# A change to a kernel

A Trainium2 kernel in Tile. Each change is traced through the code before it is run; then its result is given, and at the end why.

## The inputs

From the reference program:

~~~python
D_MODEL = 1024
BATCH = 1
SEQ = 512
DEPTH = 1
CHUNK = 64
N_HEADS = 16
N_KV_HEADS = 4
HEAD_DIM = 64
WINDOW = 128
WINDOW_CHUNKS = WINDOW // CHUNK
N_BUCKETS = 32
MAX_DISTANCE = 128
LRU_WIDTH = D_MODEL
LRU_BLOCKS = 16
LRU_BLOCK = LRU_WIDTH // LRU_BLOCKS
CONV_WIDTH = 4
LRU_C = 8.0
D_FF = 2816
RMS_EPS = 1e-6
Q_W = N_HEADS * HEAD_DIM
KV_W = N_KV_HEADS * HEAD_DIM
IN_W = Q_W + 2 * KV_W + 2 * LRU_WIDTH
N_BRANCHES = 2
NEG_INF = -1e30
kernel_name = "hybrid_rglru_swa_sink_macaron"
_drawn_inputs = setup_inputs
def setup_inputs(seed: int = 0) -> dict:
    key = jax.random.key(seed)
    ks = jax.random.split(key, 32)
    f32 = jnp.float32
    L, D = DEPTH, D_MODEL
    def nrm(k, shape, scale):
        return jax.random.normal(k, shape, f32) * scale
    def gain(k):
        return 1.0 + 0.05 * jax.random.normal(k, (L, D), f32)
    a0 = jax.random.uniform(ks[10], (L, LRU_WIDTH), f32, 0.9, 0.999)
    return {
        "x": jax.random.normal(ks[0], (BATCH, SEQ, D), f32),
        "ffn1_pre_g": gain(ks[1]),
        "ffn1_w1": nrm(ks[2], (L, D, D_FF), D ** -0.5),
        "ffn1_w3": nrm(ks[3], (L, D, D_FF), D ** -0.5),
        "ffn1_w2": nrm(ks[4], (L, D_FF, D), D_FF ** -0.5),
        "ffn1_post_g": gain(ks[5]),
        "mix_pre_g": gain(ks[6]),
        "w_in": nrm(ks[7], (L, D, IN_W), D ** -0.5),
        "conv_w": nrm(ks[8], (L, CONV_WIDTH, LRU_WIDTH), CONV_WIDTH ** -0.5),
        "conv_b": nrm(ks[9], (L, LRU_WIDTH), 0.02),
        "rg_a_w": nrm(ks[11], (L, LRU_BLOCKS, LRU_BLOCK, LRU_BLOCK), LRU_BLOCK ** -0.5),
        "rg_a_b": nrm(ks[12], (L, LRU_WIDTH), 0.1),
        "rg_x_w": nrm(ks[13], (L, LRU_BLOCKS, LRU_BLOCK, LRU_BLOCK), LRU_BLOCK ** -0.5),
        "rg_x_b": nrm(ks[14], (L, LRU_WIDTH), 0.1),
        "lru_lambda": jnp.log(a0) - jnp.log1p(-a0),
        "w_lru_out": nrm(ks[15], (L, LRU_WIDTH, D), LRU_WIDTH ** -0.5),
        "attn_sinks": nrm(ks[16], (L, N_HEADS), 0.5),
        "rel_bias": nrm(ks[17], (N_BUCKETS, N_HEADS), 0.5),
        "w_attn_out": nrm(ks[18], (L, Q_W, D), Q_W ** -0.5),
        "w_gate": nrm(ks[19], (L, D, N_BRANCHES * D), D ** -0.5),
        "b_gate": nrm(ks[20], (L, N_BRANCHES * D), 0.1),
        "w_o": nrm(ks[21], (L, D, D), D ** -0.5),
        "mix_post_g": gain(ks[22]),
        "ffn2_pre_g": gain(ks[23]),
        "ffn2_w1": nrm(ks[24], (L, D, D_FF), D ** -0.5),
        "ffn2_w3": nrm(ks[25], (L, D, D_FF), D ** -0.5),
        "ffn2_w2": nrm(ks[26], (L, D_FF, D), D_FF ** -0.5),
        "ffn2_post_g": gain(ks[27]),
    }
def setup_inputs(seed=0):
    import zlib
    import numpy as np
    out = dict(_drawn_inputs(seed))
    spreads = {}
    factors = {'rg_a_b': 3.773, 'attn_sinks': 8.0, 'ffn2_post_g': 3.935}
    for name, (base, spread) in spreads.items():
        noise = np.random.default_rng([zlib.crc32(name.encode()), seed]).standard_normal(out[name].shape)
        drawn = base * np.exp(spread * noise) if base else spread * noise
        out[name] = __import__('jax').numpy.asarray(drawn.astype(out[name].dtype))
    for name, factor in factors.items():
        out[name] = (out[name] * factor).astype(out[name].dtype)
    return out
~~~

## The kernel

This version passes the check below. Parts that the changes do not touch are left out, as marked.

~~~python
from contextlib import ExitStack
import numpy as np
import concourse.bass as bass
import concourse.tile as tile
from concourse import mybir
from concourse._compat import with_exitstack
from concourse.masks import make_identity
F32 = mybir.dt.float32
F32R = mybir.dt.float32r
AF = mybir.ActivationFunctionType
ALU = mybir.AluOpType
P = 128
SEQ = 512
D = 1024
KT = D // P
D_FF = 2816
FT = D_FF // P
NT = SEQ // P
N_HEADS = 16
# ... lines 20 to 22 left out
EPS = 1e-6
# ... lines 24 to 40 left out
def hybrid_layer(ctx: ExitStack, tc: tile.TileContext, a: dict, out: bass.AP):
    nc = tc.nc
    act, dve, pool, pe, sp = nc.scalar, nc.vector, nc.gpsimd, nc.tensor, nc.sync
    cp = ctx.enter_context(tc.tile_pool(name="cp", bufs=1))
# ... lines 45 to 48 left out
    def slot(shape, dt=F32, name="s"):
        uid[0] += 1
        return sb.tile(shape, dt, tag="slot", name=f"{name}_{uid[0]}")
    def bank(name="ps"):
        uid[0] += 1
        return pp.tile([P, 512], F32, tag="ps", name=f"{name}_{uid[0]}")
    def small(w, name="m", bufs=4):
        uid[0] += 1
        return sm.tile([P, w], F32, tag=f"sm{w}", name=f"{name}_{uid[0]}", bufs={1: 11, 4: 12}.get(w, bufs))
    def f32(ap):
        return ap.bitcast(F32)
# ... lines 60 to 65 left out
    veps = cp.tile([P, NT], F32, name="veps")
    cp.tile([P, 168], F32, name="gap")
    sm.tile([P, 240], F32, name="gap2", bufs=1)
    uT = cp.tile([P, 2, KT, SEQ], F32R, name="uT")
    h = {}
    h_scr = tc.dram_tile([NT, P, D], F32, name="h_scr")
    def h_load(src):
        for t in range(NT):
# ... lines 74 to 81 stand in the diff
            order.extend([(na, i), (nb, i)])
        for i in range(n, FT, 2):
# ... lines 84 to 90 stand in the diff
    order += [("wq", 0), ("wq", 1)]
    paired.update(range(len(order), len(order) + 8))
    order += [("xg", i) for i in range(8)]
    att_units = [("wq", 2), ("lru", 0), ("wq", 3), ("lru", 1), ("wq", 4), ("wq", 5), ("lru", 2), ("lru", 3)]
    att_units += [("wq", 6), ("lru", 4), ("wq", 7), ("lru", 5), ("lru", 6), ("lru", 7)]
    att_units += [("wg", i) for i in range(8, WGP)]
    order += att_units
    paired.update(range(len(order), len(order) + 16 - WGP))
    order += [("wg", i) for i in range(WGP, 16)]
# ... lines 100 to 106 stand in the diff
    def dma_one(k):
        if k not in loaded:
            nm, i = order[k]
            raws[k] = slot([P, D], name=f"raw_{nm}{i}")
            sp.dma_start(out=raws[k], in_=a[nm][i * P : (i + 1) * P, :])
            loaded.add(k)
    def dma_to(n):
        while st["dma"] < min(n, len(order)):
            dma_one(st["dma"])
            st["dma"] += 1
    def split_dma(r, src, shape=(P, D), hi=None):
        lo = slot(list(shape), F32R, name="wlo")
        if hi is None:
            hi = slot(list(shape), F32R, name="whi")
            act.activation(hi, r, AF.Copy)
        act.activation(lo, r, AF.Copy, scale=-1.0)
        pool.dma_start(out=lo, in_=src, accum_op=ALU.add)
        return hi, lo
    def split_to(n):
        while st["split"] < min(n, len(order)) and st["split"] not in paired:
            k = st["split"]
            dma_to(k + 1)
            r = raws.pop(k)
            if order[k] in BY_DMA:
                nm, i = order[k]
                pairs[k] = split_dma(r, a[nm][i * P : (i + 1) * P, :])
            else:
                hi = slot([P, D], F32R, name="whi")
                lo = slot([P, D], F32R, name="wlo")
                if order[k] in BY_POOL:
                    pool.tensor_copy(hi, r)
                else:
                    act.activation(hi, r, AF.Copy)
                dve.tensor_tensor(out=lo, in0=r, in1=f32(hi), op=ALU.subtract)
                pairs[k] = (hi, lo)
            st["split"] += 1
    def get(nm, i, ahead=2, rawahead=3):
        k = st["get"]
        assert order[k] == (nm, i), (order[k], nm, i)
        dma_to(k + 1 + ahead)
        split_to(k + 1 + ahead)
        dma_to(st["split"] + rawahead)
        st["get"] += 1
        return pairs.pop(k)
    due = []
    now = [0]
    def later(n, fn, rank=1):
        uid[0] += 1
        due.append((now[0] + n, rank, uid[0], fn))
    def point(flush=False):
        now[0] += 1
        while True:
            first = min((d[0] for d in due), default=None)
            if first is None or (first > now[0] and not flush):
                return
            item = min(d for d in due if d[0] == first) if flush else min((d for d in due if d[0] <= now[0]), key=lambda d: d[1:])
            due.remove(item)
            item[3]()
    def split2(hi, lo, src):
        act.activation(hi, src, AF.Copy)
        dve.tensor_tensor(out=lo, in0=src, in1=f32(hi), op=ALU.subtract)
    def mm_feat(ps, w, c0=0, c1=SEQ, xh=None, xl=None, ks=range(KT)):
# ... lines 169 to 178 left out
    def unit(nm, i, **kw):
        w = get(nm, i)
        ps = bank("f")
        mm_feat(ps, w, **kw)
        return ps
    def mm_tok(acc, x, t, w, first, last, ns=(0, 1)):
        wh, wl = w
        c = slice(t * P, (t + 1) * P)
        for n in ns:
            s = slice(n * 512, (n + 1) * 512)
            pe.matmul(acc[n], x[:, 0, c], wh[:, s], start=first, stop=False)
            pe.matmul(acc[n], x[:, 0, c], wl[:, s], start=False, stop=False)
            pe.matmul(acc[n], x[:, 1, c], wh[:, s], start=False, stop=last)
    NEWT = -0.5 * D**0.5
    class Rstd2:
        def first(self, ss, eps=D * EPS):
            self.b, self.v, self.r, self.e, self.r2 = (small(1, x) for x in ("b", "v", "r", "e", "r2"))
            dve.tensor_scalar(out=self.b, in0=ss[:, 0:1], scalar1=eps, scalar2=None, op0=ALU.add)
        def root(self, ss):
            act.activation(self.r, ss[:, 1:2], AF.Abs_reciprocal_sqrt, bias=self.b)
            dve.tensor_scalar(out=self.v, in0=ss[:, 1:2], scalar1=self.b, scalar2=None, op0=ALU.add)
        def value(self):
            dve.tensor_scalar(out=self.e, in0=self.r, scalar1=self.v, scalar2=self.r, op0=ALU.mult, op1=ALU.mult)
            dve.tensor_scalar(out=self.r2, in0=self.e, scalar1=-3.0, scalar2=self.r, op0=ALU.add, op1=ALU.mult)
            return self.r2
    def rstd4(s4):
        v, r, e, r2 = (small(NT, x) for x in ("v", "r", "e", "r2"))
        dve.tensor_scalar(out=v, in0=s4, scalar1=D * EPS, scalar2=None, op0=ALU.add)
# ... lines 207 to 209 left out
        dve.scalar_tensor_tensor(out=r2, in0=e, scalar=-3.0, in1=r, op0=ALU.add, op1=ALU.mult)
        dve.tensor_scalar(out=veps, in0=v, scalar1=EPS, scalar2=None, op0=ALU.mult)
        return r2
    def bcast(name):
        t = slot([P, D], name=f"bc_{name}")
# ... lines 215 to 226 stand in the diff
            if n:
                rs.root(ss)
            else:
                rs.first(ss, eps)
        r = rs.value()
        if mid:
            mid()
        if last:
            cs = [slice(0, 512), slice(512, 768), slice(768, D)]
        for n, c in enumerate(cs):
# ... lines 237 to 243 stand in the diff
        rs = Rstd2()
        def half(n, c):
            act.activation(junk[:, c], h[t][:, c], AF.Square, accum_out=ss[:, n : n + 1])
# ... lines 247 to 253 stand in the diff
        rs.root(ss)
        r = rs.value()
        dve.scalar_tensor_tensor(out=hg[:, :512], in0=ht[:, :512], scalar=r, in1=gpre[:, :512], op0=ALU.mult, op1=ALU.mult)
        act.activation(hg[:, 512:], hg[:, 512:], AF.Copy, scale=r)
        return hg
    def transpose_mm(hg):
        banks = []
        for half in range(2):
            ps = bank("tr")
            for k in range(4):
                kk = half * 4 + k
                pe.transpose(ps[:, k * P : (k + 1) * P], hg[:, kk * P : (kk + 1) * P], ident)
            banks.append(ps)
        return banks
    def transpose_out(banks, t, xf=None, parts=(0, 1)):
        c = slice(t * P, (t + 1) * P)
        for half, ps in enumerate(banks):
            ks = slice(half * 4, half * 4 + 4)
            v = ps.rearrange("p (k c) -> p k c", k=4)
            if 0 in parts:
                act.activation(uT[:, 0, ks, c], v, AF.Copy)
            if 1 in parts:
                dve.tensor_tensor(out=uT[:, 1, ks, c], in0=v, in1=f32(uT[:, 0, ks, c]), op=ALU.subtract)
        if xf:
            transpose_xf(banks, t, xf)
    def transpose_xf(banks, t, xf, halves=(0, 1)):
        for half in halves:
# ... lines 281 to 287 stand in the diff
        def accs(t):
# ... lines 289 to 314 stand in the diff
        gpost = bcast(gpost_name)
        gpre = bcast(gpre_name) if gpre_name else None
        if gpre_name:
            pool.tensor_scalar(out=gpre, in0=gpre, scalar1=NEWT, scalar2=None, op0=ALU.mult)
        us, trs = {}, {}
        ep = lambda t: D * EPS if eps is None else eps[:, t : t + 1]
        split_to(st["get"] + len(first))
        dma_to(st["split"] + 2)
        for t in range(NT):
            for ns in ((0,), (1,)):
                for k in range(F, n):
                    mm_tok(accs(t), xs[k], t, w[k], k == 0, k == n - 1, ns)
            if not gpre_name:
# ... lines 328 to 334 stand in the diff
            if t >= 1:
# ... lines 336 to 342 stand in the diff
            return
        t = NT - 1
        ws, bs = [], []
        def start(ks=range(KT)):
            i = len(bs)
            ws.append(get(*first[i], ahead=len(first) - 1 - i, rawahead=2))
            bs.append(bank("f"))
            if i < len(first) - 1:
                mm_feat(bs[i], ws[i], 0, 256, ks=ks)
        def between():
            transpose_out(trs[t - 1], t - 1, parts=(0,))
            transpose_xf(trs[t - 2], t - 2, xf, (0,))
# ... lines 355 to 361 stand in the diff
        start(range(1))
        trs[t] = transpose_mm(us[t])
        transpose_out(trs[t], t)
        transpose_xf(trs[t - 1], t - 1, xf)
        transpose_xf(trs[t], t, xf)
        if then:
            then()
        k0, k1 = range(KT // 2), range(KT // 2, KT)
        mm_feat(bs[2], ws[2], 0, 256, ks=k0[1:])
        start()
        get_ahead()
        mm_feat(bs[0], ws[0], 256, 512)
        mm_feat(bs[1], ws[1], 256, 512)
        mm_feat(bs[2], ws[2], 256, 512, ks=k0)
        mm_feat(bs[2], ws[2], ks=k1)
        mm_feat(bs[3], ws[3])
        return bs
# ... lines 379 to 402 stand in the diff
        for k in range(4):
            s = slice(k * P, (k + 1) * P)
            xh, xl = x(0, k), x(1, k)
            first = k == 0 and not more
            pe.matmul(ps, wh[:, s], xh, start=first, stop=False, skip_group_check=True)
            pe.matmul(ps, wl[:, s], xh, start=False, stop=False, skip_group_check=True)
            pe.matmul(ps, wh[:, s], xl, start=False, stop=k == 3, skip_group_check=True)
        if mark:
# ... lines 411 to 424 stand in the diff
            self.ready.add((m, i))
            k = self.k0 + 2 * m
            if i == 0:
                if k not in loaded or k + 1 not in loaded:
                    self.raws(m)
                s12, s34 = slot([P, 2 * QH], name="S12"), slot([P, 2 * QH], name="S34")
                self.w[m] = {"r": (raws.pop(k), raws.pop(k + 1)), "s": (s12, s34)}
            W = self.w[m]
            (ra, rb), (s12, s34) = W["r"], W["s"]
            a11, a12, a21, a22 = ra[:, :QH], ra[:, QH:], rb[:, :QH], rb[:, QH:]
            def both(src, w=2 * QH):
                hi = slot([P, w], F32R, name="whi")
                lo = slot([P, w], F32R, name="wlo")
                split2(hi, lo, src)
                return hi, lo
            def halves(p, a, b):
                W[a] = p[0][:, :QH], p[1][:, :QH]
                W[b] = p[0][:, QH:], p[1][:, QH:]
            def sums34(e):
                e.tensor_tensor(out=s34[:, QH:], in0=a12, in1=s12[:, QH:], op=ALU.subtract)
                e.tensor_tensor(out=s34[:, :QH], in0=a11, in1=a21, op=ALU.subtract)
            if i == 0:
                e = eng or pool
                e.tensor_tensor(out=s12[:, :QH], in0=a21, in1=a22, op=ALU.add)
                e.tensor_tensor(out=s12[:, QH:], in0=s12[:, :QH], in1=a11, op=ALU.subtract)
                if self.R is None:
                    sums34(e)
            elif i == 1:
                halves(both(ra), "a11", "a12")
            elif i == 2:
                if self.R is not None:
                    sums34(dve)
                halves(both(s12), "s1", "s2")
            elif i == 3:
                halves(both(s34), "s3", "s4")
            elif i == 4:
                t = slot([P, 2, QH], F32R, name="w22")
                split2(t[:, 0, :], t[:, 1, :], a22)
                W["a22"] = t[:, 0, :], t[:, 1, :]
            if all((m, x) in self.ready for x in range(5)):
                del W["r"], W["s"]
        def run(self, tail, hooks={}):
# ... lines 467 to 469 left out
            last = silu = lambda: None
            for n, (nm, f) in enumerate(self.jobs):
                W = self.w.pop(n)
                first = nm == self.na
                tmp = slot([P, 4, 256], name="ct")
                q1, q5, u, v = (tmp[:, i, :] for i in range(4))
# ... lines 476 to 478 left out
                bu, bx, bc = (bank("c")[:, :256] for _ in range(3))
# ... lines 480 to 494 left out
                if n == len(self.jobs) - 1:
# ... lines 496 to 498 left out
                self.prep(n + 1, 2)
                def c11():
                    mm_s(W["a12"], X["b21"], bc)
                    del W["a11"], W["a12"]
                    dve.tensor_tensor(out=c[:, 0, :256], in0=bc, in1=q1, op=ALU.add)
                if n < len(self.jobs) - 1:
                    c11()
                mm_s(W["s4"], X["b22"], bx, True)
                dve.tensor_tensor(out=c[:, 0, 256:], in0=bx, in1=u, op=ALU.add)
                self.prep(n + 1, 3)
                silu()
                silu = lambda: None
                mm_s(W["s3"], X["t3"], bu, True)
                del W["s3"], W["s4"]
                act.activation(v, bu, AF.Copy)
                dve.tensor_tensor(out=c[:, 1, 256:], in0=v, in1=q5, op=ALU.add)
                if n == len(self.jobs) - 1:
                    tail()
# ... lines 517 to 524 stand in the diff
                def last(W=W, bu=bu, c=c, f=f, first=first):
                    mm_s(W.pop("a22"), X["t4"], bu, True)
                    if first and self.R is not None:
                        act.activation(c[:, 1, :256], bu, AF.Copy)
                        dve.tensor_tensor(out=c, in0=c, in1=self.R, op=ALU.mult)
                        return lambda: act.activation(c, c, AF.Silu)
                    if first:
                        act.activation(c[:, 1, :256], bu, AF.Silu)
                        act.activation(c[:, 0, :], c[:, 0, :], AF.Silu)
# ... lines 534 to 541 stand in the diff
            X, end = self.X, len(self.jobs) - 1
            assert st["get"] == st["split"] == self.k0, (st, self.k0)
            st["get"] = st["split"] = self.k0 + 2 * len(self.jobs)
            self.raws(2)
            last = mult = parts = lambda: None
            gelu = lambda v: act.activation(v, v, AF.Gelu_apprx_tanh)
            for n, (nm, f) in enumerate(self.jobs):
                W = self.w.pop(n)
                tmp = slot([P, 4, 256], name="ct")
                q1, q5, u, v = (tmp[:, i, :] for i in range(4))
                c = slot([P, 2, SEQ], name="cc")
                bu, bx, bc = (bank("c")[:, :256] for _ in range(3))
                mm_s(W["a11"], X["b11"], bu)
                act.activation(q1, bu, AF.Copy)
                mm_s(W["s1"], X["t1"], bx)
                act.activation(q5, bx, AF.Copy)
                self.prep(n + 1, 1)
                between(n)
                last()
                mm_s(W["s2"], X["t2"], bu, True)
                act.activation(u, bu, AF.Copy)
                mult()
                self.prep(n + 1, 2)
# ... lines 565 to 585 left out
                def last(W=W, bu=bu, c=c):
# ... lines 587 to 599 left out
    class GatePairs(Pairs):
        def run(self, gz, bias, tail):
# ... lines 602 to 604 left out
            last = lambda: None
            for n, (nm, f) in enumerate(self.jobs):
                W = self.w[n]
                tmp = slot([P, 4, 256], name="ct")
                q1, q5, u, v = (tmp[:, i, :] for i in range(4))
                c = gz[f // 2] = slot([P, 2, SEQ], name="g")
                bu, bx, bc = (bank("c")[:, :256] for _ in range(3))
# ... lines 612 to 645 left out
                def last(W=W, bu=bu, c=c, gate=gate):
# ... lines 647 to 658 left out
    def load_w(u, kp):
        nm, i = order[u]
        c = slice(kp * 2 * P, (kp + 1) * 2 * P)
        sp.dma_start(out=raw3[u][:, c], in_=a[nm][i * P : (i + 1) * P, c])
    warm = slot([P, 256], F32R, name="warm")
    pool.memset(f32(warm), 0.0)
    psw = bank("w")
    for _ in range(WARM):
# ... lines 667 to 673 left out
    sp.dma_start(out=vec, in_=a["vec"])
    for kp in range(KT // 2):
# ... lines 676 to 678 left out
            load_x(2 * kp)
        load_w(1, kp)
        load_w(2, kp)
        if kp:
# ... lines 683 to 689 stand in the diff
    dma_to(NS + 3)
    dma_one(pairs_a.k0)
    dma_one(pairs_a.k0 + 1)
    make_identity(nc, ident)
    ones = slot([P, P], F32R, name="ones")
    pool.memset(f32(ones), 1.0)
    ps = [bank("f") for _ in range(NS)]
    def split_first(u, kp):
        c = slice(kp * 2 * P, (kp + 1) * 2 * P)
        hi, lo = pair3[u]
        split2(hi[:, c], lo[:, c], raw3[u][:, c])
    for k in range(KT):
# ... lines 702 to 705 left out
        act.activation(uT[:, 0, k, :], xk, AF.Copy, scale=g)
        dve.scalar_tensor_tensor(out=uT[:, 1, k, :], in0=xk, scalar=g, in1=f32(uT[:, 0, k, :]), op0=ALU.mult, op1=ALU.subtract)
# ... lines 708 to 710 left out
        s_ = slice(k * P, (k + 1) * P)
        for (hi, lo), p_ in zip(pair3, ps):
# ... lines 713 to 718 left out
    def scaled(k):
        for th in range(2):
            act.activation(xg[k // 4, th][:, k % 4, :], xts[k // 2][:, k % 2, th * 256 : th * 256 + 256], AF.Copy,
                           scale=vec[:, V_G1 + k : V_G1 + k + 1])
# ... lines 723 to 756 left out
    def bias_parts():
        t, u = oh
        n = NREL + 1
        hi, lo = u[:, n : n + N_HEADS], u[:, n + N_HEADS :]
# ... lines 761 to 763 left out
    def bias_rows():
        pse = bank("e")
        hi, lo, u = oh
# ... lines 767 to 799 left out
    def uview(hh, th):
        return lambda e, k: uT[:, e, 4 * hh + k, th * 256 : th * 256 + 256]
    def pair_view(p):
        return lambda e, k: p[e][:, k, :]
    def to_slots(src):
        p = slot([P, 4, 256], F32R, name="Xh"), slot([P, 4, 256], F32R, name="Xl")
        split2(p[0], p[1], src)
        return pair_view(p)
    def to_uT(src, hh, th):
        v = [uT[:, e, 4 * hh : 4 * hh + 4, th * 256 : th * 256 + 256] for e in range(2)]
        split2(v[0], v[1], src)
        return uview(hh, th)
    def single(nm, i, ahead):
        w = get(nm, i, ahead=ahead)
        ps.append(bank("f"))
        mm_feat(ps[-1], w)
    gates = {}
    def gate(f):
        gates[f] = slot([P, 2, SEQ], name="sw")
# ... lines 819 to 825 stand in the diff
        if f not in kept:
            kept[f] = slot([P, 2, SEQ], name="kept")
        act.activation(kept[f][:, i, :], ps[u], AF.Copy)
    def gate_kept(f):
        t = kept[f]
        dve.tensor_tensor(out=t[:, 0, :], in0=t[:, 0, :], in1=Rb[:, 0, :], op=ALU.mult)
# ... lines 832 to 839 stand in the diff
        (1, lambda: t_sum(0)), (1, lambda: t_split(0)), (2, lambda: t_sum(1)),
        (3, lambda: P_(0, 0, dve)), (3, lambda: t_split(1)), (3, squares), (4, root),
        (5, lambda: P_(0, 1)), (5, lambda: t_sum(2)), (6, factor), (6, lambda: gate(0)), (7, lambda: swiglu(0)), (6, lambda: dma_to(pairs_a.k0 + 4)),
        (7, lambda: t_sum(3)), (7, lambda: t_split(2)), (8, lambda: P_(0, 2)), (7, lambda: gate(1)), (8, lambda: swiglu(1)),
        (9, lambda: P_(0, 3)), (9, lambda: P_(0, 4)), (10, lambda: t_split(3)), (10, lambda: P_(1, 0, dve)),
        *((2 * u - 3, lambda u=u: keep(u)) for u in range(2 * NG, 2 * NC1 - 1)),
    ):
        later(n, fn)
    for k in range(4):
        scaled(k)
    split_to(NS + 2)
    for k in range(4, KT):
        scaled(k)
    xts.clear()
    for u, ahead in zip(order[NS : 2 * NC1], [1] * (2 * NC1 - NS - 1) + [0]):
        single(*u, ahead)
    point(True)
    xg.clear()
    tg.clear()
# ... lines 859 to 868 stand in the diff
        later(3, lambda f=f: swiglu_kept(f))
# ... lines 870 to 877 stand in the diff
            v = a[nm].rearrange("(i two) p q -> two p i q", two=2)
            for par, c in enumerate(cs):
                pool.dma_start(out=r[64 * par : 64 * par + 64, :, c : c + 64], in_=v[par])
        hi = slot([P, KT, P], F32R, name="rghi")
        lo = slot([P, KT, P], F32R, name="rglo")
        act.activation(hi, r, AF.Copy)
        dve.tensor_tensor(out=lo, in0=r, in1=f32(hi), op=ALU.subtract)
        return hi, lo
# ... lines 886 to 890 left out
    def conv(ps, i):
        s0 = slot([P, 2, SEQ], name="xc_t")
        lru[i] = s0
        xc = s0[:, 0, :]
        act.activation(xc, ps, AF.Identity, scale=vcol(V_CW, 24 + i), bias=vcol(V_CB, i))
        for sh in (1, 2, 3):
            dve.scalar_tensor_tensor(
                out=xc[:, sh:], in0=ps[:, : SEQ - sh], scalar=vcol(V_CW, 8 * (3 - sh) + i),
                in1=xc[:, sh:], op0=ALU.mult, op1=ALU.add)
    def rg_gates(i):
# ... lines 901 to 903 left out
        xs = slot([P, 2, SEQ], F32R, name="xcs")
# ... lines 905 to 919 left out
        two = (rg_wait.pop(i - 1), me)
# ... lines 921 to 932 left out
        act.activation(e, t, AF.Exp, scale=cneg[:, i : i + 1], bias=cneg[:, i : i + 1])
        act.activation(t, t, AF.Tanh, scale=chalf[:, i : i + 1], bias=chalf[:, i : i + 1])
# ... lines 935 to 941 left out
        act.activation(t, t, AF.Sqrt, scale=0.25)
# ... lines 943 to 966 left out
    for n, (key, o_) in enumerate((("t1", (0, 0)), ("t3", (0, 1)), ("t2", (1, 1)), ("t4", (1, 0)))):
        later(T_AT[0][n], lambda key=key, o_=o_: t_hi(key, xf[o_]), 3)
        later(T_AT[1][n], lambda key=key, o_=o_: t_lo(key, xf.pop(o_)), 3)
    for i, p in enumerate(PREP_AT):
        later(p, lambda i=i: pairs_g.prep(0, i), 3)
    later(PREP_1, lambda: pairs_g.prep(1, 0), 3)
    for n, p in enumerate(RAW_AT):
        later(p, lambda n=n: [dma_one(pairs_g.k0 + 2 * n + j) for j in range(2)], 3)
    lru, scans = {}, []
    for i, p in enumerate(CONV_AT):
        later(p, lambda i=i: conv(xr_ps[i], i))
    for i, p in enumerate(RG_AT):
        later(p, lambda i=i: rg_gates(i))
    for i in range(8):
        later(DECAY_AT[i], lambda i=i: rg_decay(i), 3)
        later(SCAN_AT[i], lambda i=i: rg_scan(i), 4)
# ... lines 983 to 991 left out
        ps = unit("wg", i)
        later(1, lambda i=i, ps=ps: gate_out(i, ps))
# ... lines 994 to 1006 left out
        ps = unit("wk", i)
        later(1, lambda i=i, ps=ps: k_out(i, ps))
# ... lines 1009 to 1014 left out
        ps = bank("v")
# ... lines 1016 to 1023 left out
        later(1, lambda t=t, o=o: v_out(t, o))
# ... lines 1025 to 1035 left out
        ps = unit("wq", i)
        later(1, lambda i=i, ps=ps: q_out(i, ps))
# ... lines 1038 to 1053 left out
    def att_s(g, j):
        n = 256 if j else 128
        k0 = (j - 1) * P if j else 0
# ... lines 1057 to 1070 left out
        def scores():
            for x in range(4):
                dve.tensor_tensor_reduce(
                    out=pt[:, x, b0:256], in0=pss[x // 2][:, (x % 2) * 256 : (x % 2) * 256 + n], in1=BT[g][:, x, b0:256],
                    scale=1.0, scalar=sk[:, x : x + 1], op0=ALU.add, op1=ALU.max, accum_out=m[:, x : x + 1])
# ... lines 1076 to 1097 left out
        for ps, kt in zip(pss, kts):
            for x in range(4):
                pe.transpose(ps[:, x * P : (x + 1) * P], pt[:, x, kt * P : (kt + 1) * P], ident)
        def out():
            for ps, kt in zip(pss, kts):
                split2(PH[:, kt, :], PL[:, kt, :], ps)
        later(ATT_LAG[3], out)
        later(ATT_LAG[4], lambda: att_o(g, j, PH, PL, kts))
    def att_o(g, j, PH, PL, kts):
# ... lines 1107 to 1109 left out
        ps = bank("o")
# ... lines 1111 to 1116 left out
        def out():
            both = slot([P, 768], name="o")
            lo = both[0:64, :512]
            if j % 2:
                dve.tensor_copy(lo, ps[64:128, :])
            else:
                act.activation(lo, ps[64:128, :], AF.Copy)
            o = both[:, 512:].rearrange("p (a q) -> p a q", a=2)
            hi_, lo_ = (x.rearrange("p (pr par q) -> p pr par q", pr=2, par=2) for x in (ps[0:64, :], lo))
            for par, r0 in ((0, 0), (1, 64)):
                dve.tensor_tensor(out=o[r0 : r0 + 64, :, :], in0=hi_[:, :, par, :], in1=lo_[:, :, par, :], op=ALU.add)
            later(1, lambda: split(o))
        def split(o):
# ... lines 1130 to 1144 left out
        later(p, lambda i=i: pairs_m.prep(0, i), 4)
    for n, p in enumerate(GRAW_AT):
        later(p, lambda n=n: dma_one(pairs_m.k0 + n), 3)
    for n, p in enumerate(TB_AT):
        later(p, lambda n=n: t_back(f"t{n + 1}"), 3)
    for n in range(len(steps)):
        later(1 + int(n * ATT_STEP) + (n >= 4), lambda n=n: emit_step(n))
    for nm, i in att_units:
        w = w_first or get(nm, i)
        w_first = None
        ps = bank("f")
# ... lines 1156 to 1179 left out
    hid, tn = Hidden(), []
    X2 = {"b11": uview(0, 0), "b21": uview(1, 0), "b22": uview(1, 1)}
    pairs_b = Pairs(("w1b", "w3b"), NC2, FT, X2, hid)
    dma_one(pairs_b.k0)
    dma_one(pairs_b.k0 + 1)
    for i, at_ in enumerate((2, 5, 7, 9, 11)):
        later(at_, lambda i=i: pairs_b.prep(0, i))
    for i in range(8):
        if i:
            w = get("wao", i)
        ps = bank("f")
        mm_feat(ps, w, xh=xh, xl=xl)
        later(1, lambda i=i, ps=ps: mg_out(i, ps))
    del xh, xl, OH, OL, KS, QS, BT
    h_load([h_scr[t] for t in range(NT)])
    xf = {(hh, th): slot([P, 4, 256], name="xf") for hh in range(2) for th in range(2)}
    def operands():
        act.activation(small(4, "tiny")[:, 0:1], vec[:, 0:1], AF.Silu)
        t = [slot([P, 4, 256], name="T") for _ in range(4)]
        tn.extend(t)
        dve.tensor_tensor(out=t[0], in0=xf[0, 1], in1=xf[0, 0], op=ALU.subtract)
        X2["t1"] = to_slots(t[0])
        dve.tensor_tensor(out=t[1], in0=xf[1, 1], in1=t[0], op=ALU.subtract)
        X2["t2"] = to_slots(t[1])
        pool.tensor_tensor(out=t[2], in0=xf[1, 1], in1=xf[0, 1], op=ALU.subtract)
# ... lines 1205 to 1222 stand in the diff
ATT_STEP = 2.2
ATT_LAG = (1, 1, 4, 1, 3, 1)
RG_LAG = 2
DECAY_AT = (9, 10, 13, 14, 17, 18, 21, 22)
# ... lines 1227 to 1232 left out
NSLOT = 42
WGP = 14
GP_AT = ((0, 36), (1, 38), (2, 39), (3, 40), (4, 42))
GRAW_AT = (29, 30)
# ... lines 1237 to 1244 stand in the diff
def _cols(w):
    k, f = w.shape
    return np.ascontiguousarray(w.reshape(k // P, P, f // P, P).transpose(2, 1, 0, 3)).reshape(-1, k)
def _chan(v):
    return v.reshape(-1, P).T
def kernel(**inputs):
# ... lines 1251 to 1253 left out
    x = i["x"].reshape(SEQ, D)
    w_in = i["w_in"][0]
    wv = w_in[:, 1280:1536].reshape(2, 4, P, 256).transpose(0, 2, 1, 3).reshape(2 * P, D)
# ... lines 1257 to 1264 left out
    host = {
        "x": x, "xT": x.T, "vec": vec, "onehot": _onehot(), "rel_bias": i["rel_bias"],
        "w1a": _cols(i["ffn1_w1"][0]), "w3a": _cols(i["ffn1_w3"][0]), "w2a": i["ffn1_w2"][0],
# ... lines 1268 to 1288 left out
~~~

## The check

Each version is built for the chip and then run in the instruction-level simulator with its race detector on. The run must end, and the outputs must be finite and agree with the reference within bounds. A version can fail by a data race, a semaphore race, a deadlock, NaN or inf, wrong values, a read of memory that it has not written, or a refusal by the build. The simulator fills memory that was never written with NaN and refuses most reads of bytes that still belong to an earlier tile. Tile gives a tile its slot at its first write; tiles of one tag take their slots in the order in which the code first writes them, while other ready work may be reordered; a deadlock over slots is found when the kernel is built. The race detector takes semaphore waits and drains, with what follows from them, as order. Queue order serves between TensorE's matmuls and transposes, except in the row-tile case below; on another engine it does not order a compute instruction's write after an earlier compute instruction's read, whatever the distance. It also counts as data races, when nothing orders them, two engines on one PSUM bank and 32-partition quadrant, reads included; two matmuls from different row tiles of one tiling mode into one bank and quadrant; and two Pool instructions in which different Q7 cores both read or both write the same 16 partitions, the cores being counted from each operand's start partition. A wait on an engine's compute instruction covers its earlier compute instructions. Most reads of SBUF or PSUM bytes last written under another tensor's name are refused, padding included.

## Change 1, to the kernel above

~~~diff
--- before.py
+++ after.py
@@ -74,8 +74,8 @@
             h[t] = slot([P, D], name="h")
             sp.dma_start(out=h[t], in_=src[t])
     order = []
-    def want(name, n):
-        order.extend((name, i) for i in range(n))
+    def want(name, n, first=0):
+        order.extend((name, i) for i in range(first, n))
     paired = set()
     def want_ffn(na, nb, n):
         for i in range(n):
@@ -84,7 +84,7 @@
             paired.update(range(len(order), len(order) + 4))
             order.extend([(na, i), (na, i + 1), (nb, i), (nb, i + 1)])
     want_ffn("w1a", "w3a", NC1)
-    want("w2a", FT)
+    want("w2a", FT, SF)
     order += [("xr", i) for i in range(8)]
     order += [("wg", i) for i in range(8)]
     order += [("wk", 0), ("wk", 1), ("wv", 0), ("wv", 1)]
@@ -100,7 +100,7 @@
     order += [("wao", i) for i in range(8)]
     want("wo", 8)
     want_ffn("w1b", "w3b", NC2)
-    want("w2b", FT)
+    want("w2b", FT, SF)
     st = {"dma": 0, "split": 0, "get": 0}
     raws, pairs = {}, {}
     loaded = set()
@@ -215,12 +215,16 @@
         src = a[name]
         pool.dma_start(out=t, in_=bass.AP(tensor=src.tensor, offset=src.offset, ap=[[0, P], [1, D]]))
         return t
-    def post_norm(acc, t, gpost, scale, dst, after=None, last=False, eps=D * EPS, mid=None):
+    def post_norm(acc, t, gpost, scale, dst, after=None, last=False, eps=D * EPS, mid=None, part=None):
         ss = small(2, "ss")
         fg = slot([P, D], name="fg")
         junk = slot([P, D], name="junk")
         cs = [slice(n * 512, (n + 1) * 512) for n in range(2)]
         rs = Rstd2()
+        if part:
+            for n, o in enumerate(part):
+                dve.tensor_tensor(out=o, in0=acc[n], in1=o, op=ALU.add)
+            acc = part
         for n, c in enumerate(cs):
             act.activation(junk[:, c], acc[n], AF.Square, accum_out=ss[:, n : n + 1])
             dve.scalar_tensor_tensor(out=fg[:, c], in0=acc[n], scalar=scale, in1=gpost[:, c], op0=ALU.mult, op1=ALU.mult)
@@ -237,7 +241,7 @@
             dve.scalar_tensor_tensor(out=dst[:, c], in0=fg[:, c], scalar=r, in1=h[t][:, c], op0=ALU.mult, op1=ALU.add)
             if after:
                 after(n, c)
-    def norms(acc, t, gpost, scale, gpre, spill, eps, mid=None):
+    def norms(acc, t, gpost, scale, gpre, spill, eps, mid=None, part=None):
         hg = slot([P, D], name="hg")
         junk = slot([P, D], name="junk")
         ss = small(2, "ss")
@@ -247,7 +251,7 @@
             if n:
                 rs.first(ss)
                 dve.tensor_tensor(out=hg[:, c], in0=h[t][:, c], in1=gpre[:, c], op=ALU.mult)
-        post_norm(acc, t, gpost, scale * NEWT, h[t], half, eps=eps, mid=mid)
+        post_norm(acc, t, gpost, scale * NEWT, h[t], half, eps=eps, mid=mid, part=part)
         ht = h[t]
         if spill:
             sp.dma_start(out=h_scr[t], in_=h.pop(t))
@@ -281,7 +285,7 @@
             ps = banks[half]
             v = ps.rearrange("p (k c) -> p k c", k=4)
             act.activation(xf[half, t // 2][:, :, (t % 2) * P : (t % 2 + 1) * P], v, AF.Copy)
-    def tok_gemm(nm, xs, n, R, gpost_name, scale, gpre_name, first, x_to=None, xf=None, spill=False, then=None, eps=None):
+    def tok_gemm(nm, xs, n, R, gpost_name, scale, gpre_name, first, x_to=None, xf=None, spill=False, then=None, eps=None, pre=None):
         F = n - R
         acc = {}
         w = {}
@@ -289,26 +293,29 @@
             if t not in acc:
                 acc[t] = [bank("acc"), bank("acc")]
             return acc[t]
-        pre = min(2, F)
         x_to = x_to or (lambda k: None)
-        for k in range(pre):
-            x_to(k + 1)
-            w[k] = get(nm, k, ahead=pre - k + 1)
         if pre:
+            pre.run()
+        else:
+            both = min(2, F)
+            for k in range(both):
+                x_to(k + 1)
+                w[k] = get(nm, k, ahead=both - k + 1)
             for tt in ((0, 1), (2, 3)):
-                for k in range(pre):
+                for k in range(both):
                     for t in tt:
                         mm_tok(accs(t), xs[k], t, w[k], k == 0, False)
                         if t % 2:
                             point()
-        for k in range(pre, F):
-            x_to(k + 2)
-            w[k] = get(nm, k, ahead=2 + (R - 2) * (k + 1) // F)
-            for t in range(NT):
-                mm_tok(accs(t), xs[k], t, w[k], k == 0, False)
-                if t % 2:
-                    point()
+            for k in range(both, F):
+                x_to(k + 2)
+                w[k] = get(nm, k, ahead=2 + (R - 2) * (k + 1) // F)
+                for t in range(NT):
+                    mm_tok(accs(t), xs[k], t, w[k], k == 0, False)
+                    if t % 2:
+                        point()
         point(True)
+        part = pre.part if pre else lambda t: None
         for k in range(F, n):
             x_to(k + 1)
             w[k] = get(nm, k, ahead=max(0, n - 1 - k), rawahead=2)
@@ -328,7 +335,7 @@
                 o = slot([P, D], name="o")
                 def store(nn, c, t=t, o=o):
                     sp.dma_start(out=out[t * P : (t + 1) * P, c], in_=o[:, c])
-                post_norm(acc[t], t, gpost, scale * NEWT, o, store, t == NT - 1)
+                post_norm(acc[t], t, gpost, scale * NEWT, o, store, t == NT - 1, part=part(t))
                 continue
             if t == NT - 1:
                 break
@@ -336,7 +343,7 @@
                 trs[t - 1] = transpose_mm(us[t - 1])
             if t == NT - 2:
                 transpose_out(trs[t - 1], t - 1)
-            us[t] = norms(acc[t], t, gpost, scale, gpre, spill, ep(t))
+            us[t] = norms(acc[t], t, gpost, scale, gpre, spill, ep(t), part=part(t))
             if t == 1:
                 transpose_out(trs[t - 1], t - 1, xf)
         if not gpre_name:
@@ -355,7 +362,7 @@
         start(range(3))
         trs[t - 1] = transpose_mm(us[t - 1])
         mm_feat(bs[0], ws[0], 0, 256, ks=range(3, KT))
-        us[t] = norms(acc[t], t, gpost, scale, gpre, spill, ep(t), between)
+        us[t] = norms(acc[t], t, gpost, scale, gpre, spill, ep(t), between, part(t))
         transpose_out(trs[t - 1], t - 1, parts=(1,))
         transpose_xf(trs[t - 2], t - 2, xf, (1,))
         start()
@@ -379,24 +386,133 @@
     def get_ahead():
         split_to(st["get"] + 2)
         dma_to(st["split"] + 3)
-    def silu_mul(ps1, ps3, t=None):
+    def silu_mul(ps1, ps3, t=None, out=None):
         t = t or slot([P, 2, SEQ], name="sw")
+        out = t[:, 1, :] if out is None else out
         act.activation(t[:, 0, :], ps1, AF.Silu)
-        dve.tensor_tensor(out=t[:, 1, :], in0=ps3, in1=t[:, 0, :], op=ALU.mult)
-        return t[:, 1, :]
+        dve.tensor_tensor(out=out, in0=ps3, in1=t[:, 0, :], op=ALU.mult)
+        return out
     class Hidden:
         def __init__(self):
-            self.f, self.t, self.done = [], {}, 0
+            self.f, self.t, self.done, self.eo = {}, {}, SF, {}
+        def place(self, f, own=None):
+            if f >= SF:
+                return own
+            g = f // 4
+            if g not in self.eo:
+                self.eo[g] = [slot([P, 2, SEQ], name="hEO") for _ in range(2)]
+            return self.eo[g][f % 2][:, f // 2 % 2, :]
         def to(self, n):
-            while self.done < min(n, len(self.f)):
-                assert self.f[self.done] is not None
+            while self.done < n and self.done in self.f:
                 hT = slot([P, 2, SEQ], F32R, name="hT")
-                split2(hT[:, 0, :], hT[:, 1, :], self.f[self.done])
-                self.f[self.done] = None
+                split2(hT[:, 0, :], hT[:, 1, :], self.f.pop(self.done))
                 self.t[self.done] = hT
                 self.done += 1
         def __getitem__(self, k):
             return self.t[k]
+    class Halves:
+        GS = (1, 2, 3, 0)
+        LOADS = (("b11", 0), ("b11", 1), ("b12", 0), ("b11", 2), ("b12", 1), ("b11", 3), ("b12", 2), ("b12", 3),
+                 *((b, i) for b in ("b22", "b21") for i in range(4)))
+        PRODUCTS = (("b11", 0, 0), ("b12", 0, 1), ("b12", 0, 1), ("b21", 1, 0), ("b11", 0, 0), ("b22", 1, 0), ("b21", 1, 1))
+        NAMES = ("m1", "m5", "m6", "m2", "m7", "m3", "m4")
+        def __init__(self, nm, hid, hooks):
+            self.nm, self.hid, self.hooks = nm, hid, hooks
+            self.raw, self.ops, self.loaded, self.ready = {}, {}, 0, 0
+            self.bank, self.c = {}, {}
+        def load(self, n):
+            while self.loaded < min(n, len(self.LOADS)):
+                b, i = self.LOADS[self.loaded]
+                g = self.GS[i]
+                r = self.raw[b, i] = slot([P, 2, 512], name=f"raw_{self.nm}")
+                src = a[self.nm]
+                row = (4 * g + int(b[1]) - 1) * P
+                sp.dma_start(out=r, in_=bass.AP(
+                    tensor=src.tensor, offset=src.offset + row * D + 512 * (int(b[2]) - 1), ap=[[D, P], [2 * P * D, 2], [1, 512]]))
+                self.loaded += 1
+        def x(self, i, odd, half):
+            return self.hid.eo[self.GS[i]][odd][:, :, half * 256 : half * 256 + 256]
+        def sums(self, m, i):
+            T = lambda o, p, q, op, e=pool: e.tensor_tensor(out=self.raw[o, i], in0=self.raw[p, i], in1=self.raw[q, i], op=op)
+            S = lambda o, p, q, op, e: e.tensor_tensor(out=self.x(i, *o), in0=self.x(i, *p), in1=self.x(i, *q), op=op)
+            if m == "first":
+                T("b12", "b12", "b11", ALU.subtract)
+                S((0, 1), (0, 1), (1, 1), ALU.add, dve)
+            elif m == "m5":
+                T("b12", "b22", "b12", ALU.subtract)
+                S((0, 1), (0, 1), (0, 0), ALU.subtract, dve)
+            elif m == "m6":
+                T("b11", "b12", "b11", ALU.subtract)
+                S((0, 0), (1, 1), (0, 1), ALU.subtract, dve)
+            elif m == "m2":
+                S((1, 0), (1, 0), (0, 1), ALU.subtract, pool)
+                T("b21", "b21", "b12", ALU.subtract)
+        def prep(self, n):
+            while self.ready < min(n, 28):
+                u = self.ready
+                self.ready += 1
+                m, i = u // 4, u % 4
+                self.load(min(u + 9, 16))
+                b, odd, half = self.PRODUCTS[m]
+                hi, lo = (slot([P, 2, 512], F32R, name=x) for x in ("whi", "wlo"))
+                if u < 3:
+                    xs = slot([P, 2, 2, 256], F32R, name="hx")
+                else:
+                    xs = uT[:, :, (u + 1) % 8, :].rearrange("p e (j c) -> p e j c", j=2)
+                src = self.raw[b, i]
+                act.activation(hi, src, AF.Copy)
+                if (m, i) in LO_DMA:
+                    act.activation(lo, src, AF.Copy, scale=-1.0)
+                    pool.dma_start(out=lo, in_=src, accum_op=ALU.add)
+                xsrc = self.x(i, odd, half)
+                act.activation(xs[:, 0, :, :], xsrc, AF.Copy)
+                if (m, i) not in LO_DMA:
+                    dve.tensor_tensor(out=lo, in0=src, in1=f32(hi), op=ALU.subtract)
+                dve.tensor_tensor(out=xs[:, 1, :, :], in0=xsrc, in1=f32(xs[:, 0, :, :]), op=ALU.subtract)
+                self.ops[u] = hi, lo, xs
+                self.sums(self.NAMES[m], i)
+                if m == 0:
+                    self.sums("first", i)
+        def unit(self, u):
+            m = u // 4
+            key = "bu" if self.NAMES[m] in ("m1", "m6", "m7", "m4") else "bx" if self.NAMES[m] in ("m5", "m3") else "bc"
+            start = key not in self.bank
+            if start:
+                self.bank[key] = [bank("hw") for _ in range(2)]
+            hi, lo, xs = self.ops.pop(u)
+            for j in range(2):
+                for t, ps in enumerate(self.bank[key]):
+                    c = slice(t * P, (t + 1) * P)
+                    first = start and j == 0
+                    pe.matmul(ps, xs[:, 0, j, c], hi[:, j, :], start=first, stop=False, skip_group_check=True)
+                    pe.matmul(ps, xs[:, 0, j, c], lo[:, j, :], start=False, stop=False, skip_group_check=True)
+                    pe.matmul(ps, xs[:, 1, j, c], hi[:, j, :], start=False, stop=u % 4 == 3, skip_group_check=True)
+        def out(self, m):
+            copy, add = {"m1": ("q1", "bu"), "m5": ("q5", "bx"), "m6": ("u", "bu"), "m4": ("v", "bu")}, {
+                "m2": ("q1", "bc"), "m7": ("q5", "bu"), "m3": ("u", "bx")}
+            if m in copy:
+                k, b = copy[m]
+                self.c[k] = slot([P, 2, 512], name="hc")
+                for t, ps in enumerate(self.bank[b]):
+                    act.activation(self.c[k][:, t, :], ps, AF.Copy)
+            else:
+                k, b = add[m]
+                for t, ps in enumerate(self.bank[b]):
+                    o = self.c[k][:, t, :]
+                    dve.tensor_tensor(out=o, in0=ps, in1=o, op=ALU.add)
+        def part(self, t):
+            return [self.c[k][:, t % 2, :] for k in (("q1", "u"), ("v", "q5"))[t // 2]]
+        def run(self):
+            for u in range(28):
+                self.prep(u + 4)
+                for fn in self.hooks.get(u, ()):
+                    fn()
+                self.unit(u)
+                if u % 4 == 3:
+                    later(2, lambda m=self.NAMES[u // 4]: self.out(m), 0)
+                point()
+            self.raw.clear()
+            self.hid.eo.clear()
     QH = 4 * P
     def mm_s(wa, x, ps, more=False, mark=True):
         wh, wl = wa
@@ -411,14 +527,16 @@
             point()
     class Pairs:
         def __init__(self, names, f0, f1, X, hid=None, R=None):
-            self.R = R
+            self.R, self.more = R, None
             self.jobs = [(nm, f) for f in range(f0, f1, 2) for nm in names]
             self.na, self.X, self.hid = names[0], X, hid
             self.k0 = order.index((self.na, f0))
             self.w, self.c1, self.ready = {}, {}, set()
         def raws(self, m):
-            k = self.k0 + 2 * len(self.jobs)
-            dma_to(min(self.k0 + 2 * m + 2, k) + max(0, m + 1 - len(self.jobs)))
+            k, more = self.k0 + 2 * len(self.jobs), max(0, m + 1 - len(self.jobs))
+            dma_to(min(self.k0 + 2 * m + 2, k) + (0 if self.more else more))
+            if self.more and more:
+                self.more(2 * more)
         def prep(self, m, i, eng=None):
             if m >= len(self.jobs) or (m, i) in self.ready:
                 return
@@ -517,8 +635,10 @@
                     c11()
                 if not first:
                     c1 = self.c1[f]
-                    dve.tensor_tensor(out=c1[:, 0, :], in0=c1[:, 0, :], in1=c[:, 0, :], op=ALU.mult)
-                    dve.tensor_tensor(out=c1[:, 1, 256:], in0=c1[:, 1, 256:], in1=c[:, 1, 256:], op=ALU.mult)
+                    to = self.hid.f
+                    to.update((f + i, self.hid.place(f + i, c1[:, i, :])) for i in range(2))
+                    dve.tensor_tensor(out=to[f], in0=c1[:, 0, :], in1=c[:, 0, :], op=ALU.mult)
+                    dve.tensor_tensor(out=to[f + 1][:, 256:], in0=c1[:, 1, 256:], in1=c[:, 1, 256:], op=ALU.mult)
                 self.prep(n + 1, 4)
                 self.prep(n + 2, 0)
                 self.raws(n + 3)
@@ -534,8 +654,7 @@
                         act.activation(c[:, 1, 256:], c[:, 1, 256:], AF.Silu)
                     else:
                         c1 = self.c1.pop(f)
-                        dve.tensor_tensor(out=c1[:, 1, :256], in0=bu, in1=c1[:, 1, :256], op=ALU.mult)
-                        self.hid.f += [c1[:, 0, :], c1[:, 1, :]]
+                        dve.tensor_tensor(out=self.hid.f[f + 1][:, :256], in0=bu, in1=c1[:, 1, :256], op=ALU.mult)
             last()
     class GeluPairs(Pairs):
         def run(self, scans, yh, yl, tail, between):
@@ -683,7 +802,6 @@
             load_x(2 * kp + 1)
     dma_to(NS + 2)
     hid, X1 = Hidden(), {}
-    hid.f = [None] * NC1
     Rb = slot([P, 2, SEQ], name="Rb")
     pairs_a = Pairs(("w1a", "w3a"), NC1, FT, X1, hid, Rb)
     h_load([a["x"][t * P : (t + 1) * P, :] for t in range(NT)])
@@ -819,7 +937,7 @@
         dve.tensor_tensor(out=gates[f][:, 0, :], in0=ps[2 * f], in1=Rb[:, 0, :], op=ALU.mult)
     def swiglu(f):
         t = gates.pop(f)
-        hid.f[f] = silu_mul(t[:, 0, :], ps[2 * f + 1], t)
+        hid.f[f] = silu_mul(t[:, 0, :], ps[2 * f + 1], t, hid.place(f))
     kept = {}
     def keep(u):
         f, i = u // 2, u % 2
@@ -832,8 +950,8 @@
         act.activation(t[:, 0, :], t[:, 0, :], AF.Silu)
     def swiglu_kept(f):
         t = kept.pop(f)
-        dve.tensor_tensor(out=t[:, 1, :], in0=t[:, 0, :], in1=t[:, 1, :], op=ALU.mult)
-        hid.f[f] = t[:, 1, :]
+        hid.f[f] = hid.place(f)
+        dve.tensor_tensor(out=hid.f[f], in0=t[:, 0, :], in1=t[:, 1, :], op=ALU.mult)
     X1.update((b, uview(*q)) for b, q in (("b11", (0, 0)), ("b21", (1, 0)), ("b22", (1, 1))))
     P_ = pairs_a.prep
     for n, fn in (
@@ -859,10 +977,16 @@
     late = {(0, 1): [lambda: keep(2 * NC1 - 1)], (1, 1): [bias_in], (2, 3): [bias_parts], (3, 1): [bias_rows]}
     for i in range(P // 16):
         late[4 + i, 1] = [lambda i=i: bias_spread(i)]
-    def w2_ahead():
-        hid.to(hid.done + 1)
-        split_to(st["split"] + 1)
-    pairs_a.run(w2_ahead, late)
+    def tail_hooks(hid):
+        def some(n):
+            hid.to(n)
+            split_to(st["get"] + n - SF)
+        return {u: [lambda n=n: (dma_to(st["get"] + n - SF + 1), some(n))] for u, n in zip((16, 18, 20, 22, 24, 26), range(SF + 1, FT + 1))}
+    h.clear()
+    half = Halves("w2a", hid, tail_hooks(hid))
+    half.hooks.setdefault(12, []).append(lambda: h_load([a["x"][t * P : (t + 1) * P, :] for t in range(NT)]))
+    pairs_a.more = half.load
+    pairs_a.run(lambda: half.prep(half.ready + 1), late)
     X1 = pairs_a = late = None
     for f in range(NG, NC1):
         later(1, lambda f=f: gate_kept(f))
@@ -870,8 +994,8 @@
     later(10, softplus)
     xf = {(hh, th): slot([P, 4, 256], name="xf") for hh in range(2) for th in range(2)}
     bs = tok_gemm(
-        "w2a", hid, FT, RF, "ffn1_post_g", 0.5, "mix_pre_g", [("xr", i) for i in range(4)], hid.to, xf=xf, spill=True, eps=veps)
-    hid = None
+        "w2a", hid, FT, RF, "ffn1_post_g", 0.5, "mix_pre_g", [("xr", i) for i in range(4)], hid.to, xf=xf, spill=True, eps=veps, pre=half)
+    hid = half = None
     def rg_load():
         r = slot([P, KT, P], name="rgraw")
         for nm, cs in (("rg_a_w", (0, 64)), ("rg_x_w", (64, 0))):
@@ -1205,18 +1329,21 @@
         pairs_b.prep(1, 0)
     bs = tok_gemm(
         "wo", mg, KT, RO, "mix_post_g", 1.0, "ffn2_pre_g",
-        [("w1b", 0), ("w3b", 0), ("w1b", 1), ("w3b", 1)], xf=xf, then=operands)
+        [("w1b", 0), ("w3b", 0), ("w1b", 1), ("w3b", 1)], xf=xf, spill=True, then=operands)
     dve.tensor_tensor(out=tn[3], in0=xf[1, 0], in1=tn[1], op=ALU.subtract)
     xf.clear()
-    hid.f.append(silu_mul(bs[0], bs[1]))
+    hid.f[0] = silu_mul(bs[0], bs[1], out=hid.place(0))
     X2["t3"] = to_slots(tn[2])
-    hid.f.append(silu_mul(bs[2], bs[3]))
+    hid.f[1] = silu_mul(bs[2], bs[3], out=hid.place(1))
     del bs
     late = {(0, 1): [lambda: X2.update(t4=to_uT(tn[3], 0, 1)), tn.clear]}
     pairs_b.prep(1, 1)
-    pairs_b.run(w2_ahead, late)
+    half = Halves("w2b", hid, tail_hooks(hid))
+    half.hooks.setdefault(12, []).append(lambda: h_load([h_scr[t] for t in range(NT)]))
+    pairs_b.more = half.load
+    pairs_b.run(lambda: half.prep(half.ready + 1), late)
     X2 = pairs_b = None
-    tok_gemm("w2b", hid, FT, RF, "ffn2_post_g", 0.5, None, [], hid.to)
+    tok_gemm("w2b", hid, FT, RF, "ffn2_post_g", 0.5, None, [], hid.to, pre=half)
 CONV_AT = (0, 1, 2, 4, 5, 6, 8, 10)
 RG_AT = (3, 5, 7, 9, 11, 13, 15, 17)
 WARM = 18
@@ -1237,8 +1364,10 @@
 TB_AT = (34, 35, 36, 37)
 BY_DMA = {("wg", i) for i in range(2)}
 BY_POOL = {("wg", i) for i in range(2, 8)} | {("wk", 0), ("wk", 1)}
-RF = 7
+SF = 16
+RF = FT - SF
 RO = 6
+LO_DMA = {(m, i) for m in range(1, 7) for i in (1, 3)}
 NC1 = 4
 NG = 2
 NC2 = 2
~~~

### Trace

1. Hunks in order.
- `want(name, n, first=0)`; w2a and w2b enter `order` only from SF=16.
- `post_norm`/`norms` take `part`, adding an SBUF partial to the PSUM accumulator.
- `tok_gemm` takes `pre`: `pre.run()` replaces the k<F loops.
- `silu_mul` takes `out`; `Hidden` becomes a dict with `place`, holding even/odd tiles `eo[g]` in tag "slot".
- New class `Halves`: 16 raw tiles, 28 units, `hw` banks, and result tiles q1, q5, u, v.
- `Pairs` gains `more` and writes products through `place`.
- `hid.f = [None] * NC1` goes; `swiglu` and `swiglu_kept` write into `place(f)`.
- Tail hooks, `h.clear()`, an h reload at unit 12; FFN2 likewise, with `spill=True` on wo. RF becomes FT-SF=6, and LO_DMA is added.

2. Weight layout. For b21 in group g, `row = (4g+1)*P` with ap `[[D,P],[2*P*D,2],[1,512]]` gives row tiles 4g+1 and 4g+3. `place` puts f in `eo[g][f % 2][:, f // 2 % 2, :]`, so odd f=4g+1 and 4g+3 sit at 0 and 1. The contraction indices agree.

3. Does the seven-product algebra hold? Let A11=(0,0), A12=(1,0), A21=(0,1), A22=(1,1).
- "first": b12=B12-B11=T1, (0,1)=A21+A22=S1. m5=S1·T1.
- After m5: b12=B22-T1=T2, (0,1)=S1-A11=S2. m6=S2·T2.
- After m6: b11=T2-B11=B22-B12=T3, (0,0)=A22-S2=A11-A21=S3. m7=S3·T3.
- After m2: (1,0)=A12-S2=S4, b21=B21-T2. m3=S4·B22, m4=A22·(B21-T2).
- Outputs: q1=P1+P2=C11, u=(P1+P6)+(P5+P3)=C12, q5=(P1+P6+P7)+P5=C22, v=P1+P6+P7+m4=C21.
`part(t)` returns (q1,u) for t 0 and 1, and (v,q5) for t 2 and 3. The signs and quadrants close.

4. Could an `hw` bank be overwritten before `out` reads it? `later(2, ...)` after u=3 fires at the second point, after unit 4, which writes bx, while m1's out reads bu. m5's out (bx) follows unit 8 (bu), m6's (bu) follows unit 12 (bc), m7's (bu) follows unit 20 (bx), and m3's (bx) follows unit 24 (bu). m4's falls to `point(True)`. Each next product uses another key, and six banks suffice. Within a key only the first matmul of each bank has start=True, so the written-bits stay set for m6, m7 and m4, as the Trainium skill's PSUM page describes for start-less matmuls. Closed.

5. Who writes each `eo` tile before `prep` reads it? GS=(1,2,3,0), so unit 3 (m=0, i=3) takes group 0. Its operand is `self.x(3, 0, 0)` = `eo[0][0][:, :, 0:256]`: f=0 in index 0 and f=2 in index 1. Then `sums("first", 3)` reads (0,1) and (1,1): f=0, 2 and f=1, 3 in the second token half.
- f=0 and f=1 are written by `swiglu(0)` and `swiglu(1)`, since NG=2 leaves those two with `gates`. They fire in the early schedule.
- f=2 and f=3 come from `keep` and `swiglu_kept`. The latter calls `hid.place(f)` and writes `hid.f[f]`.

6. When is `swiglu_kept(2)` traced? After `pairs_a.run(...)` returns come `later(1, ... gate_kept(f))` and `later(3, ... swiglu_kept(f))` for f=2, 3. Both need later `point()` calls. The next call is `tok_gemm("w2a", ..., pre=half)`, which reaches `pre.run()` after only building containers. In `run`, u=0 executes `self.prep(u + 4)` = `prep(4)`, so units 0 to 3 are traced before the first `point()`. That point gives now+1 (gate_kept), and swiglu_kept needs the third, after unit 2. The only `point()` calls in between are those that follow `self.unit`, so nothing flushes the list earlier. If the tail already prepared unit 3, the read is earlier still.

7. Is there another writer? `eo[0][0]` was allocated by `place(0)`, and `swiglu(0)` wrote only `[:, 0, :]`. Index 1 is f=2's, whose sole writer is `swiglu_kept(2)`. Hence `act.activation(xs[:, 0, :, :], xsrc, AF.Copy)` at unit 3 reads 256 columns of a half that this tile never had written. Dependencies follow traced order, so no wait on the later write exists. The bytes are NaN or an earlier slot tenant's; slots have been reused by then, and either is a read of unwritten memory. The following `first` sum reads f=2 and f=3 in the same way and then stores into them, after which `swiglu_kept` would overwrite those sums. The read stands on every schedule.

8. FFN2: `hid.f[0]` and `hid.f[1]` are written straight after `tok_gemm`, and f=2, 3 come from pairs_b (NC2=2) before `half` reads them. The defect of step 7 belongs to FFN1 alone.

9. The remaining k loop: `mm_tok(accs(t), xs[k], t, w[k], k == 0, k == n - 1, ns)` stands unchanged, with F=22-6=16. Thus k runs from 16 to 21 and `k == 0` is never true. The accumulators are fresh `bank("acc")` tiles on recycled banks. The skill's PSUM page says a matmul without the first flag adds where the bit is set. The old tenants were matmul outputs with set bits, so this folds another tile's data into the sum. It also lacks `skip_group_check`. This comes later in the program than step 7.

10. Slots near unit 12: b11, b22, b21 are 12 tiles, eo 8, h 4, split pairs for units 12 to 15 are 8, and results 3, or 35 of 42. b12's last readers are already traced and need no new slot. No cycle shows. The reads in LO_DMA are SWDGE accumulates with a copy before them, traced on the same `lo`; Tile orders them.

11. Forecast: the first certain fault is the read of f=2's half in `eo[0]` before `swiglu_kept` writes it. The start-less accumulators are a second fault of the same kind, which might otherwise show as wrong values. The simulator should stop at a read of memory not written under that tile.

Verdict before the run: it reads memory that it has not written, or goes out of bounds (chance of passing: 2 in 100).

### Result

The version read memory that it had not written, or went out of bounds.

~~~text
RuntimeError: Attempt to read data for sbuf tensor hEO_103_482 (id: 84) accessed memory that's potentially conflicting with
  - wlo_32_281 (line 51, id: 41)
~~~

## Trying a fix

Steps 6 and 7 found it: `hEO_103_482` is likely `eo[0][0]`, its unwritten half still holding bytes of `wlo_32_281`. `swiglu_kept` must be traced before any `Halves.prep`, so it becomes a hook of `pairs_a.run`. Step 9's missing start flag is mended too.

~~~diff
--- before.py
+++ after.py
@@ -331,5 +331,5 @@
             for ns in ((0,), (1,)):
                 for k in range(F, n):
-                    mm_tok(accs(t), xs[k], t, w[k], k == 0, k == n - 1, ns)
+                    mm_tok(accs(t), xs[k], t, w[k], k == (F if pre else 0), k == n - 1, ns)
             if not gpre_name:
                 o = slot([P, D], name="o")
@@ -978,4 +978,6 @@
     for i in range(P // 16):
         late[4 + i, 1] = [lambda i=i: bias_spread(i)]
+    for f in range(NG, NC1):
+        late[10 + f, 1] = [lambda f=f: (gate_kept(f), swiglu_kept(f))]
     def tail_hooks(hid):
         def some(n):
@@ -989,7 +991,4 @@
     pairs_a.run(lambda: half.prep(half.ready + 1), late)
     X1 = pairs_a = late = None
-    for f in range(NG, NC1):
-        later(1, lambda f=f: gate_kept(f))
-        later(3, lambda f=f: swiglu_kept(f))
     later(10, softplus)
     xf = {(hh, th): slot([P, 4, 256], name="xf") for hh in range(2) for th in range(2)}
~~~

Jobs 12 and 13 of 18 now write f=2 and f=3, after the last `keep` at job 0 and before the tail at job 17. The `kept` slots free earlier, so slot pressure should not grow. Each `acc` bank now starts at k=16. The main risks are a left-out hook position, a tail that reaches unit 3 while `uT` is still an operand, and a race that the early stop hid. Chance of passing: 72 in 100.

The patched version passed the check.

The run confirms that the write of `f=2` and `f=3` comes early enough and shows no second fault; the patched version was not run on a chip. The patch cures the fault and gives up the overlap of `gate_kept` and `swiglu_kept` with `pre.run()`. The start-flag line was not tested alone. "before any `Halves.prep`" is too wide: units 0 to 2 read groups 1 to 3. "Each `acc` bank" holds with `pre` only; `wo` starts at k=0. The hook position rested on left-out lines.

## Why change 1 failed

The stated check decides the first fault: most reads of bytes last written under another tensor's name are refused, this read among them. The old kernel was safe by order, since `tok_gemm` passed four `point()` calls before `x_to` asked for f=2 and f=3, and the assertion on `self.f[self.done]` guarded it. `Halves.x` has no such guard. A chip would be harmed (not run): the code multiplies stale bytes as hidden activations, with no wait on the later write.

The trace in hindsight. Steps 5 to 7 decided it, by the real cause.

Step 7 is false in "then stores into them", said of f=2 and f=3: `S((0, 1), (0, 1), (1, 1), ...)` stores only into the even tile, f=0 and f=2, and f=3 is only read.

Step 10 is false in "35 of 42": `place` returns `own` for f from 16, so three more tiles (f=16, 18, 20) are live, giving 38 by its own method. Left-out lines could add others.

Step 9's second fault, `k == 0` with k from 16 to 21, was not reached in the failing run. The patched version does not have it: it uses `k == (F if pre else 0)`. The passing run bears out, for the checker, the algebra of step 3 and the "No cycle shows" of step 10.

To carry over. When a change moves a consumer's reads earlier in the traced order, as a prefetch of several units before the first scheduling point does, list the deferred writers of every sub-range it reads and count the points each needs. Where a loop's first index moves, recheck the matmul start flag tied to the old index.
